# A change to a kernel

A Trainium2 kernel in Tile. Each change is traced through the code before it is run; then its result is given, and at the end why.

## The inputs

From the reference program:

~~~python
D_MODEL = 1024
BATCH = 1
SEQ = 1024
DEPTH = 1
CHUNK = 64
D_MIX = D_MODEL
SSD_WIDTH = D_MIX // 2
ATTN_WIDTH = D_MIX - SSD_WIDTH
SSD_HEAD_DIM = 64
SSD_HEADS = SSD_WIDTH // SSD_HEAD_DIM
SSD_GROUPS = 2
SSD_HPG = SSD_HEADS // SSD_GROUPS
SSD_STATE = 128
SSD_CONV = 4
SSD_CHUNK = CHUNK
XBC_DIM = SSD_WIDTH + 2 * SSD_GROUPS * SSD_STATE
ATTN_HEAD_DIM = 64
ATTN_HEADS = ATTN_WIDTH // ATTN_HEAD_DIM
LEFT_CHUNKS = 8
BAND = (LEFT_CHUNKS + 1) * CHUNK
MAX_REL = 128
N_REL = 2 * MAX_REL + 1
FFN_DIM = 2816
FFN_CONV = 3
ADA_DIM = 6 * D_MODEL
IN_SIZES = (SSD_WIDTH, XBC_DIM, SSD_HEADS, ATTN_WIDTH, ATTN_WIDTH, ATTN_WIDTH)
IN_DIM = sum(IN_SIZES)
IN_SPLITS = [int(v) for v in np.cumsum(IN_SIZES)[:-1]]
EPS = 1e-6
kernel_name = "hymba_ssd_chunkattn_convffn_adaln"
_drawn_inputs = setup_inputs
def setup_inputs(seed: int = 0) -> dict:
    key = jax.random.key(seed)
    ks = jax.random.split(key, 24)
    f32 = jnp.float32
    nrm = lambda k, shape, sc: jax.random.normal(k, shape, f32) * sc
    u = jax.random.uniform(ks[10], (DEPTH, SSD_HEADS), f32)
    dt0 = jnp.exp(u * (jnp.log(0.1) - jnp.log(0.001)) + jnp.log(0.001))
    return {
        "x": nrm(ks[0], (BATCH, SEQ, D_MODEL), 1.0),
        "c": nrm(ks[1], (BATCH, D_MODEL), 1.0),
        "norm_mix_w": 1.0 + nrm(ks[2], (DEPTH, D_MODEL), 0.05),
        "w_ada": nrm(ks[3], (DEPTH, D_MODEL, ADA_DIM), 0.02),
        "b_ada": nrm(ks[4], (DEPTH, ADA_DIM), 0.02),
        "w_in": nrm(ks[5], (DEPTH, D_MODEL, IN_DIM), D_MODEL ** -0.5),
        "ssd_conv_w": nrm(ks[6], (DEPTH, SSD_CONV, XBC_DIM), SSD_CONV ** -0.5),
        "ssd_conv_b": nrm(ks[7], (DEPTH, XBC_DIM), 0.02),
        "dt_bias": dt0 + jnp.log(-jnp.expm1(-dt0)),
        "a_log": jnp.log(jax.random.uniform(ks[8], (DEPTH, SSD_HEADS), f32, 1.0, 16.0)),
        "d_skip": 1.0 + nrm(ks[9], (DEPTH, SSD_HEADS), 0.1),
        "ssd_norm_w": 1.0 + nrm(ks[11], (DEPTH, SSD_WIDTH), 0.05),
        "rel_bias": nrm(ks[12], (DEPTH, ATTN_HEADS, N_REL), 0.5),
        "w_out": nrm(ks[13], (DEPTH, D_MIX, D_MODEL), D_MIX ** -0.5),
        "norm_ffn_w": 1.0 + nrm(ks[14], (DEPTH, D_MODEL), 0.05),
        "w_up": nrm(ks[15], (DEPTH, D_MODEL, 2 * FFN_DIM), D_MODEL ** -0.5),
        "ffn_conv_w": nrm(ks[16], (DEPTH, FFN_CONV, 2 * FFN_DIM), FFN_CONV ** -0.5),
        "w_down": nrm(ks[17], (DEPTH, FFN_DIM, D_MODEL), FFN_DIM ** -0.5),
        "final_norm_w": 1.0 + nrm(ks[18], (D_MODEL,), 0.05),
    }
def setup_inputs(seed=0):
    import zlib
    import numpy as np
    out = dict(_drawn_inputs(seed))
    spreads = {}
    factors = {'norm_mix_w': 3.016,
     'ssd_conv_b': 7.607,
     'd_skip': 27.256,
     'ssd_norm_w': 4.061,
     'rel_bias': 3.727,
     'norm_ffn_w': 2.862}
    for name, (base, spread) in spreads.items():
        noise = np.random.default_rng([zlib.crc32(name.encode()), seed]).standard_normal(out[name].shape)
        drawn = base * np.exp(spread * noise) if base else spread * noise
        out[name] = __import__('jax').numpy.asarray(drawn.astype(out[name].dtype))
    for name, factor in factors.items():
        out[name] = (out[name] * factor).astype(out[name].dtype)
    return out
~~~

## The kernel

This version passes the check below. Parts that the changes do not touch are left out, as marked.

~~~python
from contextlib import ExitStack
import numpy as np
import concourse.bass as bass
import concourse.tile as tile
from concourse import mybir
from concourse.masks import make_identity
from concourse._compat import with_exitstack
F32 = mybir.dt.float32
F32R = mybir.dt.float32r
AF = mybir.ActivationFunctionType
ALU = mybir.AluOpType
PSUM = bass.MemoryType.PSUM
P = 128
D = 1024
# ... lines 15 to 28 left out
XS = (4, 6, 7, 7)
# ... lines 30 to 34 left out
SH_M, SC_M, G_M, SH_F, SC_F, G_F = (8 * i for i in range(6))
# ... lines 36 to 122 left out
def attention_plan(start=85850, slack=60, ahead=(0.72, 1.18)):
# ... lines 124 to 129 left out
    A = {128: 410, 256: 510, 384: 620, 512: 730, 640: 830}
# ... lines 131 to 214 left out
                    pl.add(("H",) + a, "A", H[w], [("T",) + a], pr + .01 * t, "pt", ("W",) + a)
                    pl.add(("L",) + a, "V", L[w], [("H",) + a], pr + .01 * t)
                    deps = [("L",) + a] + ([("W", p, g, h, t - 1)] if t else [])
                    if p >= 2:
                        deps += [("VL", p, 2, k) for k in range(g + 1)]
                    pl.add(("W",) + a, "PE", sum(2 * max(111, (c + 32) / 2.4) for c in cols), deps, pr + .01 * t - .005,
                           "pv" if t == 0 else None, ("Y", p, g, h))
                deps = []
                if g == 0 and p:
                    deps = [("m", p) if p > 1 else ("m", 1)]
                pl.add(("C", p, g, h), "A", 590, [("W",) + a], pr - .1)
                pl.add(("Y", p, g, h), "V", 690, [("C", p, g, h)] + deps, pr - .1)
                for r in range(4):
                    i = 4 * g + r
                    last = max(t for t, bank in enumerate(BANKS[g]) if any(r in key_rows(g, j) for j in bank))
                    pl.add(("PF", p, i, h), "D", 0, [("T", p, g, h, last)])
    for p in (2, 3):
        for hh in range(2):
            pl.add(("VH", p, 2, hh), "A", 600, [("W", p - 2, 1, h, 4) for h in range(2)], 4 * p - 5, at=start + 7000)
            pl.add(("VL", p, 2, hh), "V", 690, [("VH", p, 2, hh)], 4 * p - 5)
    for n in range(7):
        deps = ([], [("m", 0)], [("VL", 2, 2, 0), ("VL", 2, 2, 1)], [("VL", 3, 2, 0), ("VL", 3, 2, 1)])[n] if n < 4 else [
            ("X", 2, 7, 0), ("X", 2, 7, 1)]
        pl.add(("mload", n), "D", 8000 if n < 2 else 7000 if n < 4 else 9000, deps, at=start + 11000)
        pl.add(("m", n), "V", 1220, [("mload", n)], 90)
    return pl
@with_exitstack
def tile_block(ctx: ExitStack, tc: tile.TileContext, x, ccol, pk, w_ada, w_first, w_ft, w_z,
               w_out, w_up, w_down, bias, fnw, xt, out, dbg=None):
    nc = tc.nc
    V, A, T, G = (InOrder(tc, e) for e in (nc.vector, nc.scalar, nc.tensor, nc.gpsimd))
    def dump(name, ap):
        if dbg and name in dbg:
            nc.sync.dma_start(dbg[name], ap)
    def mm3(ps, lh, ll, rh, rl, start, stop, more=False):
        T.matmul(ps, lh, rh, start=start, stop=False, skip_group_check=more)
        T.matmul(ps, lh, rl, start=False, stop=False, skip_group_check=more)
        T.matmul(ps, ll, rh, start=False, stop=stop, skip_group_check=more)
    def split(hi, lo, src, ehi, elo, scale=None, at=None):
        if scale is not None:
            with tc.issue_after(at) if at else ExitStack():
                A.activation(hi, src, AF.Copy, scale=scale)
            V.scalar_tensor_tensor(lo, src, scale, f32(hi), op0=ALU.mult, op1=ALU.subtract)
            return
        i = A.activation(hi, src, AF.Copy) if ehi is A else ehi.tensor_copy(hi, src)
        return i, elo.tensor_tensor(lo, src, f32(hi), ALU.subtract)
    const = ctx.enter_context(tc.tile_pool(name="const", bufs=1))
    rw = ctx.enter_context(tc.tile_pool(name="rw", bufs=1, reuse_waits="tile"))
    es_l = ExitStack()
    wu = es_l.enter_context(tc.tile_pool(name="wu", bufs=2, reuse_waits="tile"))
    dram = ctx.enter_context(tc.tile_pool(name="dram", bufs=1, space=bass.MemoryType.DRAM))
    pkc = const.tile([P, KT + NFFN], F32, name="pkt")
    cc, pkt = pkc[:, 0:KT], pkc[:, KT:]
    pkr = const.tile([P, NPK - NFFN], F32, name="pkr")
    rows_ = rw.tile([P, 2, D], F32, tag="w0", name="rows")
    rowa, rowb = rows_[:, 0, :], rows_[:, 1, :]
    raws = rw.tile([P, 2, D], F32, tag="w1", name="raws")
    ident = const.tile([P, P], F32, name="ident")
    mhalf = const.tile([P, 8], F32, name="mhalf")
    modc = const.tile([P, 48], F32, name="modc")
    st1 = const.tile([P, 64], F32, name="st1")
    stc = [0]
    def stat(n=1):
        if stc[0] + n > 64:
            stc[0] = 0
        a = st1[:, stc[0]:stc[0] + n]
        stc[0] += n
        return a
    powd = []
    def rstd(ms, eps=EPS):
        n = ms.shape[-1]
        r = stat(n)
        G.tensor_scalar(ms, ms, eps, 1.0, op0=ALU.add, op1=ALU.mult)
        powd[:] = [G.tensor_tensor(r, ms, mhalf[:, 0:n], ALU.pow).ins]
        return r
    nc.sync.dma_start(pkc, ccol)
    make_identity(nc, ident)
    G.memset(mhalf, -0.5)
    G.memset(mhalf[:, 7:8], EPS)
    rawc = [0]
# ... lines 295 to 303 stand in the diff
    def cols_to_dram(cols, ps, t, d):
        T.matmul(ps, cols, ident, start=True, stop=True)
        A.activation(t, ps, AF.Copy)
        nc.sync.dma_start(d, t)
    wls = []
    def wu_pair(src, hieng, loeng):
        t = raw_tile()
        nc.sync.dma_start(t, src)
        wh = wu.tile([P, 1024], F32R, tag="wh", name="wh")
        if not wls:
            wls.append(wu.tile([P, 2, 1024], F32R, tag="w2", bufs=1, name="wl"))
        wl = wls[0][:, rawc[0] % 2, :]
        split(wh, wl, t, hieng, loeng)
        return wh, wl
    es_ht = ExitStack()
    htp = es_ht.enter_context(tc.tile_pool(name="htp", bufs=1, side="left", reuse_waits="tile"))
    hth, htl = ([htp.tile([P, 4, KT, P], F32R, tag=f"{n}{i}", name=f"h{n}{i}") for i in range(2)]
                for n in "HL")
    def ht(hh, kt):
        return hth[hh][:, :, kt, :], htl[hh][:, :, kt, :]
    def c4(ap):
        return ap.rearrange("p (a b) -> p a b", a=4)
    pad = ctx.enter_context(tc.tile_pool(name="pad", bufs=1, side="right"))
    pad.tile([P, 8], F32, name="pad")
    es_y = ExitStack()
    yp = es_y.enter_context(tc.tile_pool(name="yp", bufs=1, side="right"))
    es_at = ExitStack()
    qkp = es_at.enter_context(tc.tile_pool(name="qkp", bufs=12, side="right"))
    vp = es_at.enter_context(tc.tile_pool(name="vp", bufs=1, side="right"))
    es_p1 = ExitStack()
    psv = es_p1.enter_context(tc.tile_pool(name="psv", bufs=1, space=PSUM, reuse_waits="tile"))
    es_0 = ExitStack()
    s0 = es_0.enter_context(tc.tile_pool(name="s0", bufs=1, side="right"))
    ps0b = es_0.enter_context(tc.tile_pool(name="ps0b", bufs=1, space=PSUM, side="right"))
    es_0a = ExitStack()
    ps0 = es_0a.enter_context(tc.tile_pool(name="ps0", bufs=1, space=PSUM))
    def qk_tile(dt):
        return qkp.tile([P, 1024], dt, tag="qk", name="qk")
    amix2 = const.tile([P, 16], F32, name="amix")
    amix, am1 = amix2[:, 0:8], amix2[:, 8:16]
    bmix = const.tile([P, 8], F32, name="bmix")
    affn = const.tile([P, 8], F32, name="affn")
    bffn = const.tile([P, 8], F32, name="bffn")
    def mod_scale(dst, sc, nw, kt, n=1):
        t = stat(n)
        V.tensor_tensor(t, modc[:, sc + kt:sc + kt + n], pkt[:, B_ADA + sc + kt:B_ADA + sc + kt + n],
                        ALU.add)
        V.scalar_tensor_tensor(dst[:, kt:kt + n], t, 1.0, pkr[:, nw - NFFN + kt:nw - NFFN + kt + n],
                               op0=ALU.add, op1=ALU.mult)
    def mod_shift(dst, sh, kt, n=1):
        return V.tensor_tensor(dst[:, kt:kt + n], modc[:, sh + kt:sh + kt + n],
                        pkt[:, B_ADA + sh + kt:B_ADA + sh + kt + n], ALU.add)
    na2 = const.tile([P, 16], F32, name="na")
    na, ctmp = na2[:, 0:8], na2[:, 8:16]
    qk = {}
    vv = vp.tile([P, NT, 2, 2, 2, 64], F32R, name="v")
    def new_pair(p):
        names = ("kl", "kh", "q") if p == 1 else ("q", "kh", "kl")
        qk[p] = {n: [qk_tile(F32R) for _ in range(2)] for n in names}
    evs = []
    def ev_tile():
        return evs[-1]()
    def evac_steps(p, which, hh, ps):
        d = qk[p]
        c = slice(hh * 512, hh * 512 + 512)
        up, dn = slice(64, 128), slice(0, 64)
        def move(dst, o, src, r, sc):
            nc.sync.dma_start(f32(dst[o, c]), f32(src[r, sc]))
        if which == 0:
            q0, q1 = d["q"]
            lo = ev_tile()
            qc, lc = q0[:, c], lo
            A.activation(qc, ps, AF.Copy, scale=0.125)
            move(q1, up, q0, up, c)
            yield
            vi = V.scalar_tensor_tensor(lc, ps, 0.125, f32(qc), op0=ALU.mult, op1=ALU.subtract)
            move(q1, dn, lo, up, slice(0, 512))
            move(q0, up, lo, dn, slice(0, 512))
        else:
            (kh0, kh1), (kl0, kl1) = d["kh"], d["kl"]
# ... lines 384 to 403 left out
        st = s_tile()
# ... lines 405 to 410 left out
        return A.activation(dst, xt, AF.Square, scale=1.0 / 32.0, accum_out=ms)
# ... lines 412 to 419 left out
    def rstd_row():
        rrow.append(ps0.tile([P, 512], F32, tag="tp0", bufs=2, name="rrow"))
        for j in range(4):
            T.transpose(rrow[0][:, j * P:(j + 1) * P], xr[4 + j].to_broadcast([P, P]), ident)
# ... lines 424 to 435 left out
    def h_block(hh, kt, tps=None):
# ... lines 437 to 455 left out
    for st in range(NT):
        xts.append(qk_tile(F32))
    new_pair(0)
    def x_load(st):
        return nc.sync.dma_start(xts[st], x[st * P:(st + 1) * P, :])
    def x_square(st, eng):
        ms = stat()
        junk = (s0.tile([P, D], F32, tag="junk", name="junk") if eng is A
                else wu.tile([P, 1024], F32, tag="wh", name="xjunk"))
        if eng is A:
            norm_to(xts[st], junk, ms)
            if st > 3:
                A.activation(ms, ms, AF.Identity, bias=mhalf[:, 7:8])
        else:
            V.tensor_tensor_reduce(out=junk, in0=xts[st], in1=xts[st], scale=1.0 / D, scalar=EPS,
                                   op0=ALU.mult, op1=ALU.add, accum_out=ms)
        return ms
    rlast = []
    def x_rstd(ms):
        r = stat()
        with tc.issue_after(rlast[0]) if rlast else ExitStack():
            rlast[:] = [G.tensor_tensor(r, ms, mhalf[:, 0:1], ALU.pow).ins]
        return r
    def x_scale(st, r, eng, c=slice(0, D)):
# ... lines 480 to 490 left out
    for st in range(4):
        xl3 = x_load(st)
# ... lines 493 to 509 left out
    def row_c(j):
        V.tensor_copy(rowa[:, 512 * j:512 * j + 512], crow[j])
    adw = wu.tile([P, 2, 1024], F32, tag="w2", bufs=1, name="adat2")
    md_t = [wu.tile([P, 1024], F32, tag="wh", name="adat"), adw[:, 0, :]]
    md_p = stat(4)
    for n, t in enumerate(md_t):
        for j in range(2):
            c = slice(512 * j, 512 * j + 512)
            with tc.issue_after(xl3.ins):
                ml = nc.sync.dma_start(t[:, c], w_ada[(SC_M, SH_M)[n]][:, c])
    def mod_dot(k):
        n, j = divmod(k, 2)
        t = md_t[n][:, 512 * j:512 * j + 512]
        V.tensor_tensor_reduce(out=t, in0=t, in1=crow[j], scale=1.0, scalar=0.0,
                               op0=ALU.mult, op1=ALU.add, accum_out=md_p[:, k:k + 1])
        if k == 1:
            for j in range(2):
                V.scalar_tensor_tensor(amix[:, 0:1], md_p[:, j:j + 1], pkt[:, NMIX:NMIX + 1],
                                       amix[:, 0:1] if j else am1[:, 0:1], op0=ALU.mult, op1=ALU.add)
    row_c(0)
    first, rest = slice(0, 256), slice(256, D)
    rs = []
    for st in range(4):
        ms = x_square(st, A)
        if st == 3:
            mod_dot(0)
        V.tensor_scalar(ms, ms, EPS, None, op0=ALU.add)
        rs.append(x_rstd(ms))
        if st == 0:
            row_c(1)
        if st < 2:
            x_scale(st, rs[st], V)
    for st in (2, 3):
        x_scale(st, rs[st], A, first)
    x_scale(2, rs[2], A, rest)
    def first_qk(acc, n, hh, kts, js=slice(0, 4)):
        w = slice(n * P, (n + 1) * P)
        for kt in kts:
            mm3(c4(acc)[:, js], wsh[:, kt, w], ws_lo(kt)[:, w], *(t[:, js] for t in ht(hh, kt)),
                kt == 0 and js.start == 0, kt == KT - 1, hh == 0)
    def first_v(vps, hh, kts, bs=range(4)):
        for b in bs:
            for kt in kts:
                mm3(vps[b], hth[hh][:, b, kt, :], htl[hh][:, b, kt, :], wsh[:, kt, 256:768],
                    ws_lo(kt)[:, 256:768], kt == 0, kt == KT - 1)
    def evac_v(vps, hh, b):
        o = vv[:, 4 * hh + b].rearrange("p q h s d -> p (q h) s d")
        split(o[:, :, 0, :], o[:, :, 1, :], vps[b][:, 0:256].rearrange("p (a d) -> p a d", d=64), A, V)
        V.tensor_copy(xts[2 + hh][:, 256 * b:256 * b + 256], vps[b][:, 256:512])
    def mods_first():
        for k in (1, 2, 3):
            mod_dot(k)
        return V.scalar_tensor_tensor(bmix[:, 0:1], md_p[:, 2:3], pkt[:, B_ADA + SH_M:B_ADA + SH_M + 1],
                                      md_p[:, 3:4], op0=ALU.add, op1=ALU.add), ml.ins
    be = []
    def bias_early():
        for h in range(2):
            t = rowb[:, 512 * h:512 * h + 512]
            with tc.issue_after(xload.ins):
                nc.sync.dma_start(t, bias[h][:, 128:640])
            G.memset(t[0:64, 448:512], -1e30)
            be.append(t)
    xr = {}
    for hh in range(2):
        accs = [ps0.tile([P, 512], F32, tag="acc0", bufs=2, name="acc0") for n in range(2)]
        vps = [psv.tile([P, 512], F32, tag=t, bufs=1, name="vps") for t in ("acc", "pv")]
        vps += [ps0b.tile([P, 512], F32, tag="acc0", bufs=2, name="vps") for n in range(2)]
        split_at = KT - (1, 4)[hh]
        evs.append(lambda: s0.tile([P, D], F32R, tag="junk", name="evl")[:, 0:512])
        tail = range(split_at, KT)
        for kt in range(KT):
            if hh == 0:
                if kt == 0:
                    bm, ml = mods_first()
                else:
                    at = last_lo.ins if kt == 1 else wlo.ins
                    mod_col(SC_M + kt, wu.tile([P, 1024], F32, tag="wh", name="adat"), at, ml)
                    mod_col(SH_M + kt, adw[:, kt % 2, :], last_lo.ins if kt == 2 else at, ml)
                    V.scalar_tensor_tensor(amix[:, kt:kt + 1], modc[:, SC_M + kt:SC_M + kt + 1],
                                           pkt[:, NMIX + kt:NMIX + kt + 1], am1[:, kt:kt + 1],
# ... lines 590 to 595 stand in the diff
                    (A.activation(wsh[:, kt, :], t, AF.Copy) if kt else V.tensor_copy(wsh[:, kt, :], t))
                with tc.issue_after(bm.ins):
                    wlo = V.tensor_tensor(ws_lo(kt), t, f32(wsh[:, kt, :]), ALU.subtract)
# ... lines 599 to 606 stand in the diff
                for k in ((1, 2, 3), (4, 5), (6, 7))[kt]:
                    with tc.issue_after(vlast) if k == 1 else ExitStack():
                        hb = h_block(1, k)
                    if k == 3:
                        wpin = hb
                    mpin = [hb[1].ins]
            if hh == 0 and kt == 0:
                x_scale(3, rs[3], A, rest)
            if hh == 0 and kt < KT - 1:
                tps = h_tp(0, kt + 1)
            if hh == 0 and kt == 0:
                warm_up(WARM[5])
                V.on = A.on = T.on = False
            if hh == 0:
                for st in range(4, NT):
                    if XS[st - 4] == kt:
                        with tc.issue_after((last_lo if st == 7 else i).ins):
                            xr[st] = x_rstd(x_square(st, V if st == 7 else A))
                if kt == KT - 1:
                    for k in range(4):
                        with tc.issue_after(xload.ins):
                            xload = nc.sync.dma_start(xts[4 + k], xt[k])
                        if k == 1:
                            bias_early()
                    with tc.issue_after(xload.ins):
                        nc.sync.dma_start(pkr, pk)
            if kt < split_at:
                for n in range(2):
                    first_qk(accs[n], n, hh, (kt,))
                first_v(vps, hh, (kt,))
        T.on, T.last = True, None
        if hh == 0:
            steps = h_steps(0)
            V.on = A.on = True
            V.last = A.last = None
            for b in range(4):
                first_v(vps, 0, tail, (b,))
                if b == 2:
                    rstd_row()
                    next(steps)
                evac_v(vps, 0, b)
                if b > 1:
                    next(steps)
            vlast = V.last
            for n in range(2):
                first_qk(accs[n], n, 0, tail)
                evac_qk(0, n, 0, accs[n])
            V.on = A.on = False
        else:
            for n in range(2):
                first_qk(accs[n], n, 1, tail)
                mpin.append(evac_qk(0, n, 1, accs[n]).ins)
            es_0a.close()
            ps1 = es_p1.enter_context(tc.tile_pool(name="ps1", bufs=1, space=PSUM,
                                                   reuse_waits="tile"))
            for b in range(4):
                first_v(vps, 1, tail, (b,))
                if b == 0:
                    s00 = [score_half(0, 0, h) for h in BOTH]
                evac_v(vps, 1, b)
        T.on = False
    es_0.close()
    with tc.issue_after(mpin[-1]):
        V.tensor_scalar(pkr[:, SNW:SCW], pkr[:, SNW:SCW], 512.0 ** 0.5, None, op0=ALU.mult)
    pp = es_at.enter_context(tc.tile_pool(name="pp", bufs=8, side="right", reuse_waits="tile"))
    bp = es_at.enter_context(tc.tile_pool(name="bp", bufs=3, side="right", reuse_waits="tile"))
    ptp = es_at.enter_context(tc.tile_pool(name="ptp", bufs=1, side="right", reuse_waits="tile"))
    evp = es_at.enter_context(tc.tile_pool(name="evp", bufs=1, side="right", reuse_waits="tile"))
    evs.append(lambda: evp.tile([P, 512], F32R, tag="ev", name="ev"))
    pst = es_p1.enter_context(tc.tile_pool(name="pst", bufs=1, space=PSUM, side="right",
                                           reuse_waits="tile"))
    ya = yp.tile([P, NT, 512], F32, tag="y", name="ya")
    for hh in range(2):
        nc.sync.dma_start(ya[:, 4 * hh:4 * hh + 4, 256:512], c4(xts[2 + hh]))
    pt = ptp.tile([P, 6, 512], F32R, name="pt")
    ptc = [0]
    def p_tile():
        return pp.tile([P, 640], F32, tag="p", name="p")
    def tp_tile():
        return pst.tile([P, 512], F32, tag="tp", bufs=2, name="tp")
    class Weighted:
        def __init__(self, p, g, h):
            self.at = p, g, h
            self.left, self.parts, self.pv = sum(map(len, BANKS[g])), {}, None
        def turn(self, t):
            p, g, h = self.at
            tps, used = tp_tile(), 0
            for j in BANKS[g][t]:
                for r in key_rows(g, j):
                    c = (j - max(0, 4 * g + r - 4)) * P
                    T.transpose(tps[:, used:used + P], probs[p, 4 * g + r, h][:, c:c + P], ident)
                    used += P
            k = ptc[0] % 3
            ptc[0] += 1
            self.parts[t] = pt[:, 2 * k, 0:used], pt[:, 2 * k + 1, 0:used], tps[:, 0:used]
        def high(self, t):
            hi, lo, tps = self.parts[t]
            A.activation(hi, tps, AF.Copy)
        def low(self, t):
# ... lines 706 to 736 left out
    def conv_silu(ft, dst):
        if ft == 4:
            ps = rowb
        else:
            if ft == 6:
                ps = early["s"]
            else:
                wh, wl = wu_pair(w_ft[ft], A, V)
                ps = s_tile()
                gemm_ft(wh, wl, [ps[:, 0:512], ps[:, 512:1024]])
        w = [pkr[:, SCW + 4 * ft + j:SCW + 4 * ft + j + 1] for j in range(4)]
        A.activation(dst, ps, AF.Identity, scale=w[3], bias=pkr[:, SCB + ft:SCB + ft + 1])
# ... lines 749 to 765 left out
        off, st, pt_ = 640 - n, st_[p, i, h], probs[p, i, h]
# ... lines 767 to 783 left out
        A.activation(pv_, pv_, AF.Exp, scale=-1.0, bias=nm, accum_out=rs)
# ... lines 785 to 832 left out
        kt, k = divmod(j, 3)
# ... lines 834 to 854 left out
    def do_mload(n):
        if n < 4:
# ... lines 857 to 859 left out
            nc.sync.dma_start(t, w_ada[mod_[n][2]].rearrange("p (a b) -> p a b", a=NT))
        else:
            mod_[n] = qk_tile(F32), rowa, todo.pop(0)
            nc.sync.dma_start(mod_[n][0], w_ada[mod_[n][2]])
# ... lines 864 to 932 left out
    for ft in range(4):
        xt = bcp.tile([P, S], F32, tag="rm", bufs=2, name="xst")
        conv_mods(5 + ft, conv_silu(ft, xt))
        for hh in range(2):
# ... lines 937 to 940 left out
            A.activation(xs[:, 4 * hh:4 * hh + 4, ft * P:(ft + 1) * P],
# ... lines 942 to 997 left out
        for kt in range(KT):
# ... lines 999 to 1112 left out
    for st in range(NT):
# ... lines 1114 to 1119 left out
        if st in (0, 1, 2, 3):
# ... lines 1121 to 1126 left out
        if st in (4, 5):
# ... lines 1128 to 1130 left out
    for st in range(NT):
# ... lines 1132 to 1217 left out
    def wout_rhs(st, part, at=None):
# ... lines 1219 to 1224 left out
    def wout_half(n, ks=slice(0, 8), fill=()):
        st, part = n // 2, n % 2
        if ks.start == 0:
            if part == 0:
                if not xrs:
                    xrs.append(wu.tile([P, 2, 2, 512], F32, tag="w2", bufs=1, name="xr"))
# ... lines 1231 to 1248 left out
    def wout_row(st, first=(), mid=(), end=()):
        xr = xr_.pop(st)
        m = [stat(), stat()]
        for dh in range(2):
# ... lines 1253 to 1258 left out
            V.tensor_tensor(xr[:, dh, :], src, xr[:, dh, :], ALU.add)
            nc.scalar.dma_start(x1d[st * P:(st + 1) * P, halves[dh]], xr[:, dh, :])
            A.activation(x1[dh][:, st, :], xr[:, dh, :], AF.Square, scale=1.0 / 32.0, accum_out=m[dh])
        for fn in mid:
            fn()
        scale_[:] = [(st, xr, rstd2(m))]
# ... lines 1265 to 1269 left out
    def row_scale(at=None):
        for st, xr, r in scale_:
            for dh in range(2):
                with tc.issue_after(at) if at else ExitStack():
                    if st == NT - 1 and dh == 1:
                        V.tensor_scalar(x1[dh][:, st, :], xr[:, dh, :], r, None, op0=ALU.mult)
                    else:
                        A.activation(x1[dh][:, st, :], xr[:, dh, :], AF.Copy, scale=r)
# ... lines 1278 to 1731 left out
        for st in sts:
# ... lines 1733 to 1805 left out
    for st in R4:
# ... lines 1807 to 1809 left out
    for st in R4:
# ... lines 1811 to 1813 left out
    for st in R4:
        V.tensor_tensor(u2[st], p1[st], X[st], sub)
    for st in R4:
# ... lines 1817 to 1820 left out
    for st in R4:
        V.tensor_tensor(u3[st], X[st], u2[st], sub)
    for st in R4:
# ... lines 1824 to 1826 left out
    for st in R4:
# ... lines 1828 to 1831 left out
    for st in R4:
        V.tensor_tensor(u3[st], u3[st], X[st], ALU.add)
    for st in R4:
# ... lines 1835 to 1840 left out
    for st in R4:
        V.tensor_tensor(u2[st], u2[st], Z[st], ALU.add)
    for st in R4:
# ... lines 1844 to 1915 left out
def _layout(i):
# ... lines 1917 to 1930 left out
    ft = [w_in[:, 512 + P * j:512 + P * (j + 1)] for j in range(8)] + [pairs[j] for j in (3, 4, 6, 7, 9, 10)]
    w_ft = np.stack([w.reshape(KT, P, P).transpose(1, 0, 2).reshape(P, KT * P) for w in ft])
# ... lines 1933 to 1938 left out
    arrs = dict(
        x=a["x"][0], ccol=np.concatenate([cols(a["c"][0], KT), pk[:, 0:NFFN]], axis=1), pk=pk[:, NFFN:],
        w_ada=a["w_ada"][0].T.reshape(48, P, D), w_first=w_first, w_ft=w_ft, w_z=w_z,
# ... lines 1942 to 1960 left out
~~~

## The check

Each version is built for the chip and then run in the instruction-level simulator with its race detector on. The run must end, and the outputs must be finite and agree with the reference within bounds. A version can fail by a data race, a semaphore race, a deadlock, NaN or inf, wrong values, a read of memory that it has not written, or a refusal by the build. The simulator fills memory that was never written with NaN and refuses most reads of bytes that still belong to an earlier tile. Tile gives a tile its slot at its first write; tiles of one tag take their slots in the order in which the code first writes them, while other ready work may be reordered; a deadlock over slots is found when the kernel is built.

## Change 1, to the kernel above

~~~diff
--- before.py
+++ after.py
@@ -295,9 +295,10 @@
     def raw_tile(n=1024):
         rawc[0] += 1
         return raws[:, rawc[0] % 2, 0:n]
+    mload = [None]
     def mod_col(ft, t, at=None, q=None):
         with tc.issue_after(q) if q else ExitStack():
-            nc.sync.dma_start(t, w_ada[ft])
+            mload[0] = nc.sync.dma_start(t, w_ada[ft]).ins
         with tc.issue_after(at) if at else ExitStack():
             V.tensor_tensor_reduce(out=t, in0=t, in1=rowa, scale=1.0, scalar=0.0,
                                    op0=ALU.mult, op1=ALU.add, accum_out=modc[:, ft:ft + 1])
@@ -590,6 +591,9 @@
                                            op0=ALU.mult, op1=ALU.add)
                     bm = mod_shift(bmix, SH_M, kt)
                 t = raw_tile(768)
+                if kt > 5:
+                    with tc.issue_after(mload[0]):
+                        ml = x_load(kt - 2).ins
                 with tc.issue_after(ml):
                     wload = nc.sync.dma_start(t, w_first[kt])
                 with tc.issue_after(bm.ins) if not kt else ExitStack():
@@ -599,8 +603,9 @@
                 for st in range(4, NT):
                     if XL[st - 4] == kt:
                         V.tensor_copy(xts[st][:, 0:1], amix[:, min(kt, 5):min(kt, 5) + 1])
-                        with tc.issue_after(wload.ins):
-                            xload = x_load(st)
+                        if st > 5:
+                            with tc.issue_after(wload.ins):
+                                xload = x_load(st)
             if hh == 0:
                 i, last_lo = h_block(0, kt, tps=tps if kt else None)
             elif kt < 3:
~~~

### Trace

1. The hunks, in order.
 - Hunk 1 adds `mload = [None]`. `mod_col` stores in it the instruction of its latest `w_ada` load on the sync queue.
 - Hunk 2, in the `hh == 0` branch with `kt > 5`, issues `x_load(kt - 2)` after `mload[0]` and rebinds `ml`, behind which the `w_first[kt]` load is issued. It touches `xts[4]` and `xts[5]`, tag "qk", [128, 1024] fp32.
 - Hunk 3 keeps the one-column `V.tensor_copy` into `xts[st]` but guards `x_load(st)` with `if st > 5`, so stages 4 and 5 lose their load there.

2. Hunk 1: is `mload[0]` set before use? At `kt` = 0 the branch calls `mods_first()`. For `kt` ≥ 1 it calls `mod_col(SC_M + kt, ...)` and `mod_col(SH_M + kt, ...)` ahead of `t = raw_tile(768)`. At `kt` = 6 the list therefore holds the SH_M+6 load and at `kt` = 7 the SH_M+7 load. `.ins` is used the same way in `ml.ins` and `xload.ins`. The list is mutated, so no scope problem arises.

3. Hunk 2: could the ordering edges form a cycle? The added edges run sync to sync: mod load, then x load, then `w_first` load. Each points to an instruction written earlier. `x_load(4)` also waits on earlier accesses of `xts[4]`, all earlier in code order. No printed edge runs backwards, so no deadlock shows here.

4. Hunk 2 by trips. At `kt` = 0 to 5 nothing is loaded by it. At `kt` = 6, `x_load(4)` runs; at `kt` = 7, `x_load(5)` runs. Each writes `xts[st]` whole from `x[st * P:(st + 1) * P, :]`, 128 rows by 1024 columns, so shapes are in bounds.

5. Who reads `xts[4]` and `xts[5]`, and when? The reader is `for st in range(4, NT): if XS[st - 4] == kt:` with `xr[st] = x_rstd(x_square(st, ...))`, and `XS = (4, 6, 7, 7)` is unchanged. Stage 4 is squared at `kt` = 4, stage 5 at `kt` = 6, stages 6 and 7 at `kt` = 7. The new loads stand at `kt` = 6 and `kt` = 7. Each load follows its reader by two trips and one trip.

6. Can scheduling rescue that order? Tile derives dependencies from code order. With the read written first, the later DMA becomes the writer of a write-after-read pair and is held behind the Square. Waiting cannot bring the data forward. This also means the pair is ordered, so it is no race.

7. Does any other printed line fill `xts[4]` before `kt` = 4? The initial loop is `for st in range(4): xl3 = x_load(st)`, covering stages 0 to 3. The copy `V.tensor_copy(xts[st][:, 0:1], amix[...])` writes 1 of 1024 columns. `xload = nc.sync.dma_start(xts[4 + k], xt[k])` stands at `kt == KT - 1`, after the squares. `XL` is left out, but in the passing code it had to place stage 4's load by `kt` 4 and stage 5's by `kt` 6; that load is now guarded away. Lines 493 to 509 are left out and nothing is assumed of them.

8. What does the Square then read? `x_square(4, A)` calls `norm_to(xts[4], junk, ms)`, whose printed end is `A.activation(dst, xt, AF.Square, scale=1.0 / 32.0, accum_out=ms)`. It takes all 1024 columns, 1023 of them unwritten. `qkp` has 12 slots; `xts[0]` to `xts[3]` are the only "qk" tiles that printed lines write before `xts[4]`, so it gets a fresh slot holding NaN. The sum `ms` becomes NaN and would pass through `x_rstd` into `xr[4]`. The first event is the read of never-written bytes.

9. Remaining: stages 6 and 7 keep their load after `wload.ins`, so `xload` is still bound for `bias_early` and the `xt` loads. No tile is added, so space is unchanged. The DMA targets are SBUF, which is legal.

10. Weighing: the read at `kt` = 4 precedes its only load on every schedule, and stage 5 repeats it at `kt` = 6. A NaN is its consequence, not a separate fault. The forecast is a read of memory never written.

Verdict before the run: it reads memory that it has not written, or goes out of bounds (chance of passing: 4 in 100).

### Result

The version read memory that it had not written, or went out of bounds.

~~~text
RuntimeError: Attempt to read data for sbuf tensor qk_126 (id: 31) accessed memory that's partially uninitialized
~~~

## Trying a fix

Steps 5 to 8 found this: `qk_126` is a "qk" tile, likely `xts[4]`, whose Square at trip 4 precedes its load at trip 6. A repair must load stages 4 and 5 at their `XL` trips, after the one-column copy, which otherwise overwrites loaded data.

~~~diff
--- before.py
+++ after.py
@@ -592,7 +592,9 @@
                     bm = mod_shift(bmix, SH_M, kt)
                 t = raw_tile(768)
-                if kt > 5:
-                    with tc.issue_after(mload[0]):
-                        ml = x_load(kt - 2).ins
+                for st in (4, 5):
+                    if XL[st - 4] == kt:
+                        V.tensor_copy(xts[st][:, 0:1], amix[:, min(kt, 5):min(kt, 5) + 1])
+                        with tc.issue_after(mload[0] or ml):
+                            ml = x_load(st).ins
                 with tc.issue_after(ml):
                     wload = nc.sync.dma_start(t, w_first[kt])
@@ -601,10 +603,9 @@
                 with tc.issue_after(bm.ins):
                     wlo = V.tensor_tensor(ws_lo(kt), t, f32(wsh[:, kt, :]), ALU.subtract)
-                for st in range(4, NT):
+                for st in range(6, NT):
                     if XL[st - 4] == kt:
                         V.tensor_copy(xts[st][:, 0:1], amix[:, min(kt, 5):min(kt, 5) + 1])
-                        if st > 5:
-                            with tc.issue_after(wload.ins):
-                                xload = x_load(st)
+                        with tc.issue_after(wload.ins):
+                            xload = x_load(st)
             if hh == 0:
                 i, last_lo = h_block(0, kt, tps=tps if kt else None)
~~~

Stages 4 and 5 are filled in the trips where the passing kernel filled them, now between the modulation load and the `w_first` load, so each Square reads written data. The copy still precedes its load, and the `amix` column is written earlier in that trip. No tile is added and every new edge points backwards in code. The remaining risk is the changed order of the sync queue, through a semaphore race or a slot deadlock. Chance of passing: 80 in 100.

The patched version passed the check.

The run confirms that both Squares now read loaded tiles; it does not show what the moved copy or the fallback `mload[0] or ml` does alone, nor was the patched version run on a chip. The patch cures the fault. It gives up the change's late trips 6 and 7: the loads return to their `XL` trips, and only their place ahead of the `w_first` load remains. From those trips on, the rebound `ml` also puts later `mod_col` loads behind them. `XL` is left out, so its trips are inferred from the passing kernel. The wording that a repair must use those trips is too strict: a load at any trip up to its Square's, written ahead of the Square and after the one-column copy, would also feed it. Another repair, not run, keeps the late loads and sets the first two entries of `XS` to 6 and 7, since in each of those trips the Squares stand after the load, and the printed reader of `xr`, `rstd_row`, is called after the loop.

## Why change 1 failed

The deciding rule is how Tile orders accesses: it takes dependencies from program order, so a load written later only waits for the earlier read and never feeds it. Before the change, the unguarded `xload = x_load(st)` filled stages 4 and 5 ahead of their Squares.

A chip would be harmed too (not run): by the code the Square sums whatever bytes the slot holds, and `xr[4]` and `xr[5]`, which `rstd_row` transposes, are wrong.

The trace in hindsight. The forecast was right, and steps 5, 6 and 8 decided it and hold. Step 7 infers from the passing code the trips by which `XL` had to place the two loads, and step 8 attributes the printed `AF.Square` line to `norm_to`, whose header is left out; the message and the run of the patched version fit both readings. Step 3 leaves out two edges: at `kt` = 7 the rebound `ml` also goes to both `mod_col` calls, again pointing to an earlier instruction. The patched version keeps the rebinding, at the `XL` trips, and passed.

To carry over. When a change moves a load to a later loop trip, list the trip of every reader of that tile, and check that the writes ahead of each reader in program order cover all the bytes it reads; here only a one-column write did precede them.
